# One layer: differential attention, bidirectional gated linear recurrence, gated convolutional feed-forward network

A Trainium2 kernel in Tile, and a series of changes to it. Each change is traced through the code, then its result is given.

The kernel runs one layer over 1024 positions of width 1024, and `hgrn` handles one recurrence head in eight chunks of 128 positions. The tile `A` holds each chunk's 128-by-128 weights: the diagonal comes from the product of `kd` and `q`, and seven levels with `hh` from 1 to 64 fill the rest. At each level ScalarE builds `X` from halves of `K`, TensorE multiplies it with `Y` into a two-bank PSUM tile from `self.B()`, and VectorE merges that tile into `A` under level `l` of `msk`, while VectorE and GpSimd fold the gates into `K`, `Y` and `F`. Level `l` of `msk` is 1 for pairs of positions in one aligned group of 2^(l+1) but in different halves of it. The `po` matmuls then read `A`, `Y` and the chunk states `St`, and Tile orders the engines by the accesses to each tile.

## The inputs

The reference program's inputs, by name, type and shape:

~~~text
x: float32 [1, 1024, 1024]
p: float32 [1, 1, 1024, 256]
positions: int32 [1, 1024]
norm_mix_g: float32 [1, 1024]
w_in: float32 [1, 1024, 4096]
lam_q1: float32 [1, 64]
lam_k1: float32 [1, 64]
lam_q2: float32 [1, 64]
lam_k2: float32 [1, 64]
da_subln_g: float32 [1, 128]
hg_lb_gamma: float32 [2, 2, 512]
hg_norm_g: float32 [1, 128]
w_out: float32 [1, 1024, 1024]
norm_ffn_g: float32 [1, 1024]
w_ffn_gate: float32 [1, 1024, 2816]
w_ffn_up: float32 [1, 1024, 2816]
ffn_conv_w: float32 [1, 3, 2816]
ffn_conv_b: float32 [1, 2816]
w_ffn_down: float32 [1, 2816, 1024]
norm_ple_g: float32 [1, 1024]
w_ple: float32 [1, 256, 1024]
w_ple_gate: float32 [1, 1024, 1024]
final_norm_g: float32 [1024]
~~~

## The kernel

This version passes the check below. Parts that the changes do not touch are left out, as marked.

~~~python
from contextlib import ExitStack, nullcontext
import numpy as np
import concourse.bass as bass
from concourse import mybir
F32 = mybir.dt.float32
F32R = mybir.dt.float32r
I32 = mybir.dt.int32
U8 = mybir.dt.uint8
AF = mybir.ActivationFunctionType
ALU = mybir.AluOpType
AX = mybir.AxisListType
PSUM = bass.MemoryType.PSUM
P = 128
S = 1024
D = 1024
NS = S // P
EPS = 1e-6
LAMBDA_INIT = 0.2
TAIL = "tail"
BLOCKS = ("a11", "a12", "a22", "s3", "s1", "s4", "s2", "a21")
SYNC = mybir.DependencyInfo(mybir.DependencyClass.Sync, mybir.DependencyReason.DATA)
D_FF = 2816
NF = D_FF // P
MAGIC = 12582912.0
SPILLED = (0, 1, 2, 4, 5, 6)
_PI_DIGITS = "3.14159265358979323846264338327950288419716939937510582097494459230781640628620899"
def _turn_parts(scale):
    from decimal import Decimal, getcontext
    getcontext().prec = 70
    c = Decimal(scale) / (2 * Decimal(_PI_DIGITS))
    c -= int(c)
    c1 = round(c * 2**13)
    r = c - Decimal(c1) / 2**13
    c2 = round(r * 2**26)
    r -= Decimal(c2) / 2**26
    return c1 / 2.0**13, c2 / 2.0**26, float(np.float32(float(r)))
def _constants():
# ... lines 38 to 41 left out
    cst[:, 128:] = inv_freq[None, :]
    msk = np.zeros((P, 8, P), np.float32)
    i = np.arange(P)
    for l in range(7):
        b = i >> l
        msk[:, l, :] = ((b[:, None] >> 1) == (b[None, :] >> 1)) & (b[:, None] != b[None, :])
    msk[:, 7, :] = np.eye(P, dtype=np.float32)
    return cst, msk
def vw(ap, dims, off=0):
    return bass.AP(ap.tensor, ap.offset + off, [list(ap.ap[0])] + [list(d) for d in dims])
def f32(ap):
    return ap.bitcast(F32)
class Net:
    def __init__(self, ctx, tc, t):
# ... lines 56 to 59 left out
        g = self.g = ctx.enter_context(tc.tile_pool(name="g", bufs=1))
        self.psD = ctx.enter_context(tc.tile_pool(name="psD", bufs=2, space=PSUM))
        self.psB = ctx.enter_context(tc.tile_pool(name="psB", bufs=2, space=PSUM))
        self.psE = ctx.enter_context(tc.tile_pool(name="psE", bufs=4, space=PSUM))
        self.psS = ctx.enter_context(tc.tile_pool(name="psS", bufs=2, space=PSUM))
        self.pool_d = ctx.enter_context(tc.tile_pool(name="d", bufs=9))
        self.pool_w = ctx.enter_context(tc.tile_pool(name="w", bufs=6))
        self.pool_raw = ctx.enter_context(tc.tile_pool(name="raw", bufs=3))
        self.pool_c = ctx.enter_context(tc.tile_pool(name="c", bufs=15))
        self.pool_s = ctx.enter_context(tc.tile_pool(name="s", bufs=4))
        pool_dram = ctx.enter_context(tc.tile_pool(name="dram", bufs=1, space=bass.MemoryType.DRAM))
        self.xd = [pool_dram.tile([P, D], F32, name=f"xd{i}") for i in range(NS)]
        self.od = [pool_dram.tile([P, S], F32, name=f"od{i}") for i in range(8)]
        self.ed = [pool_dram.tile([P, D], F32, name=f"ed{i}") for i in range(NS)]
        self.md = [pool_dram.tile([P, 8, 512], F32, name=f"md{i}") for i in range(NF // 2)]
    def n(self, s):
        self.uid += 1
        return f"{s}{self.uid}"
    def d(self, shape, dt=F32, name="d"):
        return self.pool_d.tile([P] + shape, dt, tag="d", name=self.n(name))
    def w(self, shape, name="w"):
        return self.pool_w.tile([P] + shape, F32R, tag="w", name=self.n(name))
    def raw(self, shape):
        return self.pool_raw.tile([P] + shape, F32, tag="raw", name=self.n("raw"))
    def full(self, pool, tag, shape, dt, name, **kw):
        t = pool.tile([P, 1024], dt, tag=tag, name=self.n(name), **kw)
        n = int(np.prod(shape))
        if n < 1024:
            t = t[:, 0:n]
        if len(shape) == 1:
            return t
        d = "abcdef"[:len(shape)]
        return t.rearrange("p (%s) -> p %s" % (" ".join(d), " ".join(d)), **dict(zip(d, shape)))
    def c(self, shape, dt=F32, name="c"):
        return self.full(self.pool_c, "c", shape, dt, name)
    def c2(self, shape, dt=F32, name="e"):
        return self.full(self.pool_c2, "c2", shape, dt, name)
    def small(self, k, tag="sm", dt=F32, bufs=4):
        return self.pool_s.tile([P, k], dt, tag=f"{tag}{k}", name=self.n(tag), bufs=bufs)
    def D(self):
        return self.psD.tile([P, 512], F32, tag="D", name=self.n("D"))
    def B(self):
        return self.psB.tile([P, 1024], F32, tag="B", name=self.n("B"))
    def Sm(self):
        return self.psS.tile([P, 512], F32, tag="S", name=self.n("S"))
    def split(self, src, mk, lo_eng=None, hi_eng=None):
        nc = self.nc
        hi, lo = mk(), mk()
        self.split_into(hi, lo, src, lo_eng, hi_eng)
        return hi, lo
    def split_into(self, hi, lo, src, lo_eng=None, hi_eng=None):
        nc = self.nc
        if hi_eng is None:
            nc.scalar.activation(hi, src, AF.Copy)
        else:
            hi_eng.tensor_copy(hi, src)
        (lo_eng or nc.vector).tensor_tensor(out=lo, in0=src, in1=f32(hi), op=ALU.subtract)
    def mm3(self, out, terms, new=True):
        n = len(terms)
        for i, ((ah, al), (bh, bl)) in enumerate(terms):
            for j, (a, b) in enumerate(((ah, bh), (ah, bl), (al, bh))):
                m = self.nc.tensor.matmul(out, a, b, start=new and i == 0 and j == 0, stop=i == n - 1 and j == 2,
                                      skip_group_check=not new)
        return m.ins
    def store(self, out, in_):
        self.stores.append(self.nc.sync.dma_start(out=out, in_=in_).ins)
    def load(self, out, in_, free=False):
        n = self.lag
        with self.after(self.prev if self.prev is not None else self.stores[-n] if len(self.stores) >= n and not free else None):
            i = self.nc.sync.dma_start(out=out, in_=in_).ins
        self.loaded = i
        if self.serial:
            self.prev = i
    def after(self, i):
        return self.tc.issue_after(i) if i is not None else nullcontext()
# ... lines 135 to 148 left out
    def norm_tile(self, x, gb, tag, out=None, scratch=None):
        nc = self.nc
        xs = out if out is not None else self.c([1024])
        ssq = self.small(1, tag + "q")
        nc.scalar.activation(xs if scratch is None else scratch, x, AF.Square, accum_out=ssq)
        v = self.small(1, tag + "v")
        nc.vector.tensor_scalar(v, ssq, -0.5 / D, -0.5 * EPS, ALU.mult, ALU.add)
        r = self.rsq(v, 1, tag)
        nc.vector.scalar_tensor_tensor(xs, x, r, gb, ALU.mult, ALU.mult)
        return xs
    def new_hT(self):
        return [[[self.d([4, 512], F32R, "hT") for _ in range(2)] for _ in range(2)] for _ in range(2)]
    def put_hT(self, hT, xs, s):
        nc = self.nc
        half, o = s // 4, (s % 4) * 128
        for dg in range(2):
            ps = self.Sm()
            for j in range(4):
                k = dg * 4 + j
                nc.tensor.transpose(ps[:, j * 128:(j + 1) * 128], xs[:, k * 128:(k + 1) * 128], self.ident)
            hi, lo = hT[half][dg]
            pv = ps.rearrange("p (j s) -> p j s", j=4)
            self.split_into(hi[:, :, o:o + 128], lo[:, :, o:o + 128], pv)
    def hT_l(self, hT, k, s):
        hi, lo = hT[s // 4][k // 4]
        o = (s % 4) * 128
        return hi[:, k % 4, o:o + 128], lo[:, k % 4, o:o + 128]
    def hT_r(self, hT, k, half):
        hi, lo = hT[half][k // 4]
        return hi[:, k % 4, :], lo[:, k % 4, :]
    def setup(self):
        nc, t, g = self.nc, self.t, self.g
        cst = g.tile([P, 136], F32, name="cst")
        nc.scalar.dma_start(out=cst, in_=t["cst"])
        self.ident = cst[:, 0:128]
        self.invf = cst[:, 128:136]
        self.gb = self.gb_load("norm_mix_g")
        z = self.small(P, "warm", bufs=1)
        nc.gpsimd.memset(z, 0.0)
        ps = self.Sm()
        for _ in range(18):
            nc.tensor.matmul(ps[:, 0:128], z, z, start=True, stop=True)
    def setup2(self):
        nc, t, g = self.nc, self.t, self.g
        self.msk = g.tile([P, 8, P], U8, name="msk")
        mf = self.c([8, P])
        nc.sync.dma_start(out=mf, in_=t["msk"])
        nc.gpsimd.tensor_copy(self.msk, mf)
        st = self.c([P])
        nc.gpsimd.memset(st, 0.0)
        nc.sync.dma_start(out=st[0:66, :], in_=t["ffn_conv_w"].rearrange("o j (f p) -> (o j f) p", p=P))
        nc.sync.dma_start(out=st[66:88, :], in_=t["ffn_conv_b"].rearrange("o (f p) -> (o f) p", p=P))
# ... lines 201 to 204 left out
        ps = self.Sm()
        nc.tensor.transpose(ps[:, 0:128], st, self.ident)
        cols = self.cols = g.tile([P, P], F32, name="cols")
        nc.vector.tensor_copy(cols, ps[:, 0:128])
        self.cw = lambda j, f: cols[:, j * 22 + f: j * 22 + f + 1]
        self.cb = lambda f: cols[:, 66 + f: 67 + f]
        self.norm_g = cols[:, 105:106]
        self.ple_g = lambda k: cols[:, 106 + k:107 + k]
        self.subln = g.tile([P, 1], F32, name="subln")
        nc.vector.tensor_scalar(self.subln, cols[:, 104:105], 1.0 - LAMBDA_INIT, None, ALU.mult)
# ... lines 215 to 225 left out
        self.lb = g.tile([P, 2, 4], F32, name="lb")
        self.lb1 = g.tile([P, 2, 4], F32, name="lb1")
# ... lines 228 to 234 left out
        ls = self.small(2, "lam")
        nc.vector.tensor_reduce(ls, vw(lam, [[128, 2], [1, 64]]), AX.X, ALU.add)
        nc.scalar.activation(ls, ls, AF.Exp)
        self.nlam = g.tile([P, 1], F32, name="nlam")
        nc.vector.tensor_tensor(out=self.nlam, in0=ls[:, 1:2], in1=ls[:, 0:1], op=ALU.subtract)
        nc.vector.tensor_scalar(self.nlam, self.nlam, -LAMBDA_INIT, None, ALU.add)
    def setup_rotary(self):
# ... lines 242 to 245 left out
        pf = wk[:, 512:640]
        nc.gpsimd.memset(pf, 0.0)
        nc.sync.dma_start(out=pi[0:8, :], in_=t["positions"].rearrange("o (t p) -> (o t) p", p=P))
        v.tensor_copy(pf[0:8, :], pi[0:8, :])
        ps = self.Sm()
        nc.tensor.transpose(ps[:, 0:128], pf, self.ident)
        pos = wk[:, 640:648]
        v.tensor_copy(pos, ps[:, 0:8])
        cnt = [0]
        def T():
            cnt[0] += 64
            return wk[:, cnt[0] - 64:cnt[0]]
        def rnd(dst, src):
            v.tensor_scalar(dst, src, MAGIC, MAGIC, ALU.add, ALU.subtract)
        ang, a, r, acc, sml, q = T(), T(), T(), T(), T(), T()
        v.tensor_tensor(out=ang.rearrange("p (t f) -> p t f", t=8), in0=vw(pos, [[1, 8], [0, 8]]),
                        in1=vw(self.invf, [[0, 8], [1, 8]]), op=ALU.mult)
        inv2pi = float(np.float32(0.15915494309189535))
        first = True
        for e in (22, 11, 0):
            c1, c2, c3 = _turn_parts(2 ** e)
# ... lines 267 to 278 left out
            v.scalar_tensor_tensor(sml, a, c2, sml, ALU.mult, ALU.add)
            first = False
        v.scalar_tensor_tensor(sml, ang, inv2pi, sml, ALU.mult, ALU.add)
        rnd(q, acc)
# ... lines 283 to 285 left out
        for shift, nm in ((0.25, "cos16"), (0.0, "sin16")):
# ... lines 287 to 291 left out
            tab = g.tile([P, 8, 2, 8], F32, name=nm)
# ... lines 293 to 301 left out
        def load(n):
            for s in range(len(xts), min(n, NS)):
                xts.append(self.c2([1024], name="x"))
                self.load(out=xts[s], in_=x[0, s * P:(s + 1) * P, :])
# ... lines 306 to 315 left out
    def wcols(self, w, c0, n=128):
        hi, lo = self.w([8, n]), self.w([8, n])
        raw = self.raw([8, n])
        self.load(out=raw, in_=w[:, c0:c0 + n].rearrange("(k p) c -> p k c", p=P), free=True)
        self.split_into(hi, lo, raw, self.nc.gpsimd)
        return hi, lo
    def wpair(self, w, ca, cb, mk=None, first_eng=None):
        out = []
        for kg in range(2):
            mk = mk or (lambda: self.w([4, 256]))
            hi, lo = mk(), mk()
            raw = self.raw([4, 256])
            for j, c0 in enumerate((ca, cb)):
                self.load(out=raw[:, :, j * 128:(j + 1) * 128],
                                       in_=w[kg * 512:(kg + 1) * 512, c0:c0 + 128].rearrange("(k p) c -> p k c", p=P), free=True)
            self.split_into(hi, lo, raw, self.nc.gpsimd if kg or first_eng is None else first_eng)
            out += [(hi[:, k, :], lo[:, k, :]) for k in range(4)]
        return out
    def wrows(self, w, r0, c0, nk, mk=None, lo_eng=None):
        out = []
        for kp in range(0, nk, 2):
            mk = mk or (lambda: self.w([2, 512]))
            hi, lo = mk(), mk()
            raw = self.raw([2, 512])
            self.load(out=raw, in_=w[r0 + kp * P:r0 + (kp + 2) * P, c0:c0 + 512].rearrange("(k p) c -> p k c", p=P))
            self.split_into(hi, lo, raw, lo_eng or self.nc.gpsimd)
            out += [(hi[:, k, :], lo[:, k, :]) for k in range(2)]
        return out
    def hg_in(self, h, st):
        t = {}
        def cols(i, name):
            hi, lo = self.wcols(self.t["w_in"][0], 1536 + 512 * i + h * 128)
            yield
            dst = t[i] = self.c([1024], name=name)
            for half in range(2):
                ps = self.D()
                self.mm3(ps, [((hi[:, k, :], lo[:, k, :]), self.hT_r(self.hT, k, half)) for k in range(8)])
                self.nc.vector.tensor_copy(dst[:, half * 512:half * 512 + 512], ps)
                yield 5.2
            if i == 2:
                self.hg_gates(h, t, st)
        return [cols(0, "q"), cols(1, "F"), cols(2, "F")]
    def hg_gates(self, h, t, st):
        nc = self.nc
        q, F = t[0], [t[1], t[2]]
        K = [self.c([1024], name="K") for _ in range(2)]
        for z in range(2):
            nc.scalar.activation(K[z], F[z], AF.Sigmoid, scale=-1.0)
            nc.scalar.activation(F[z], F[z], AF.Sigmoid)
        for z in range(2):
            nc.vector.tensor_scalar(K[z], K[z], self.lb1[:, z, h:h + 1], None, ALU.mult)
            nc.vector.tensor_scalar(F[z], F[z], self.lb1[:, z, h:h + 1], self.lb[:, z, h:h + 1], ALU.mult, ALU.add)
        st.extend([K, F, q])
    def hg_in_v(self, h, st):
        nc, w, hT = self.nc, self.t["w_in"][0], self.hT
        wp = self.wpair(w, 3072 + h * 128, 3584 + h * 128)
        yield
        v, gs = self.c([8, 128], name="v"), self.c([8, 128], name="gs")
        for s2 in range(4):
            ps = self.D()
            for j in range(2):
                s = s2 * 2 + j
                self.mm3(ps[:, j * 256:(j + 1) * 256], [(self.hT_l(hT, k, s), wp[k]) for k in range(8)])
            pv = ps.rearrange("p (j z c) -> p j z c", j=2, z=2)
            o2 = slice(2 * s2, 2 * s2 + 2)
            nc.scalar.activation(v[:, o2, :], pv[:, :, 0, :], AF.Copy)
            nc.scalar.activation(gs[:, o2, :], pv[:, :, 1, :], AF.Copy)
            yield 5.2
        sg = self.c([8, 128], name="sg")
        nc.scalar.activation(sg, gs, AF.Sigmoid)
        nc.gpsimd.tensor_tensor(out=gs, in0=gs, in1=sg, op=ALU.mult)
        st.extend([v, gs])
    def hgrn(self, h, st):
        nc = self.nc
        K, F, q = st[:3]
        kd = self.c2([1024], name="kd")
        nc.gpsimd.tensor_tensor(out=kd, in0=K[0], in1=K[1], op=ALU.add)
        Y = self.pool_d.tile([P, 2, 1024], F32, tag="Y", name=self.n("Y"), bufs=1)
        for z in range(2):
            nc.vector.tensor_tensor(out=Y[:, 1 - z, :], in0=F[z], in1=q, op=ALU.mult)
        A = self.c2([8, 128], name="A")
        ps = self.B()
        for c in range(8):
            sl = slice(c * 128, c * 128 + 128)
            nc.tensor.matmul(ps[:, sl], kd[:, sl], q[:, sl], start=True, stop=True)
        nc.vector.tensor_tensor(out=A, in0=ps.rearrange("p (c t) -> p c t", c=8),
                                in1=vw(self.ident, [[0, 8], [1, 128]]), op=ALU.mult)
        yield 3.0
        for l in range(7):
            hh = 1 << l
            n = 1024 // hh
            nb = 512 // hh
            ps = self.B()
            X = self.c2([1024], name="X")
            for z in range(2):
                nc.scalar.activation(vw(X, [[2 * hh, nb], [1, hh]], z * hh), vw(K[z], [[2 * hh, nb], [1, hh]], z * hh),
                                     AF.Copy)
            for c in range(8):
                nc.tensor.matmul(ps[:, c * 128:(c + 1) * 128], X[:, c * 128:(c + 1) * 128],
                                 vw(Y, [[2 * hh, 64 // hh], [1024 + hh, 2], [1, hh]], c * 128), start=True, stop=True)
            kf = vw(K[0], [[2 * hh, nb], [1, hh]])
            nc.vector.tensor_tensor(out=kf, in0=kf, in1=vw(F[0], [[2, nb], [0, hh]], 1), op=ALU.mult)
            kb = vw(K[1], [[2 * hh, nb], [1, hh]], hh)
            nc.gpsimd.tensor_tensor(out=kb, in0=kb, in1=vw(F[1], [[2, nb], [0, hh]]), op=ALU.mult)
            yf = vw(Y, [[2 * hh, nb], [1, hh]], 1024 + hh)
            nc.vector.tensor_tensor(out=yf, in0=yf, in1=vw(F[0], [[2, nb], [0, hh]]), op=ALU.mult)
            yb = vw(Y, [[2 * hh, nb], [1, hh]])
            nc.vector.tensor_tensor(out=yb, in0=yb, in1=vw(F[1], [[2, nb], [0, hh]], 1), op=ALU.mult)
            for z in range(2):
                nc.gpsimd.tensor_tensor(out=F[z][:, 0:n // 2], in0=vw(F[z], [[2, n // 2]]),
                                        in1=vw(F[z], [[2, n // 2]], 1), op=ALU.mult)
            nc.vector.copy_predicated(A, vw(self.msk, [[0, 8], [1, 128]], l * 128),
                                      ps.rearrange("p (c t) -> p c t", c=8))
            yield 4.0
        dec = self.small(16, "dec")
        for z in range(2):
            nc.vector.tensor_copy(dec[:, z * 8:z * 8 + 8], F[z][:, 0:8])
        yield "v"
        v, gs = st[3:]
        St, kvs = [self.c2([8, 128], name="St") for _ in range(2)], []
        for z in range(2):
            ps = self.B()
            KT = self.c2([8, 128], name="KT")
            for c in range(z, z + 7):
                nc.tensor.transpose(ps[:, c * 128:(c + 1) * 128], K[z][:, c * 128:(c + 1) * 128], self.ident)
            nc.scalar.activation(KT[:, z:z + 7, :],
                                 ps[:, z * 128:(z + 7) * 128].rearrange("p (c t) -> p c t", c=7), AF.Copy)
            kvs.append(self.B())
            for c in range(z, z + 7):
                nc.tensor.matmul(kvs[z][:, c * 128:(c + 1) * 128], KT[:, c, :], v[:, c, :], start=True, stop=True)
            yield 3.5
        for i in range(7):
            for z in range(2):
                c, to = (i, i + 1) if z == 0 else (7 - i, 6 - i)
                kvc = kvs[z][:, c * 128:(c + 1) * 128]
                if i == 0:
                    nc.vector.tensor_copy(St[z][:, to, :], kvc)
                else:
                    nc.vector.scalar_tensor_tensor(St[z][:, to, :], St[z][:, c, :], dec[:, z * 8 + c:z * 8 + c + 1],
                                                   kvc, ALU.mult, ALU.add)
        yield 4.0
        po = self.B()
        for c in range(8):
            sl = slice(c * 128, c * 128 + 128)
            nc.tensor.matmul(po[:, sl], A[:, c, :], v[:, c, :], start=True, stop=False)
            if c > 0:
                nc.tensor.matmul(po[:, sl], Y[:, 1, sl], St[0][:, c, :], start=False, stop=(c == 7))
            if c < 7:
                nc.tensor.matmul(po[:, sl], Y[:, 0, sl], St[1][:, c, :], start=False, stop=True)
        yield 5.0
        o = self.c2([8, 128], name="o")
        sq = self.c2([8, 128], name="sq")
        oT = self.oT[4 + h] = (self.c2 if 4 + h in SPILLED else self.c)([1024], name="oT")
        pov = po.rearrange("p (c t) -> p c t", c=8)
        halves = [slice(0, 4), slice(4, 8)]
        rs = []
        for hs in halves:
            nc.scalar.activation(sq[:, hs, :], pov[:, hs, :], AF.Square)
# ... lines 474 to 478 left out
        for i, hs in enumerate(halves):
            nc.vector.tensor_tensor(out=o[:, hs, :], in0=o[:, hs, :], in1=vw(rs[i], [[1, 4], [0, 128]]), op=ALU.mult)
        yield 8.0
        yield TAIL
        for half in range(2):
            ps = self.Sm()
            for j in range(4):
                nc.tensor.transpose(ps[:, j * 128:(j + 1) * 128], o[:, half * 4 + j, :], self.ident)
            nc.scalar.activation(oT[:, half * 512:half * 512 + 512], ps, AF.Copy, scale=self.norm_g)
        yield 0.9
# ... lines 489 to 504 left out
    def da_qk(self, h, out, mk=None):
        nc, w = self.nc, self.t["w_in"][0]
        wp = self.wpair(w, h * 128, 512 + h * 128, mk, self.nc.gpsimd if mk is None else self.nc.vector)
        yield
        qk = [self.c([4, 2, 128], name="qk") for _ in range(2)]
        for s2 in range(4):
# ... lines 511 to 514 left out
            pv = ps.rearrange("p (s z c) -> p s z c", s=2, z=2)
            o = slice(2 * (s2 % 2), 2 * (s2 % 2) + 2)
            nc.scalar.activation(qk[s2 // 2][:, o, 0, :], pv[:, :, 0, :], AF.Copy, scale=0.125)
            nc.scalar.activation(qk[s2 // 2][:, o, 1, :], pv[:, :, 1, :], AF.Copy)
            yield 5.2
        tmp = self.c([2, 2, 4, 4, 16])
        for half in range(2):
            t = qk[half]
            X = vw(t, [[256, 4], [64, 4], [1, 16]])
            tm = tmp[:, half]
            for i in range(2):
                nc.gpsimd.tensor_tensor(out=tm[:, i], in0=X, in1=vw(self.rot[i], [[16, 4], [0, 4], [1, 16]], half * 64),
                                        op=ALU.mult)
            nc.vector.tensor_tensor(out=vw(t, [[256, 4], [64, 4], [1, 8]]), in0=tm[:, 0, :, :, 0:8],
                                    in1=tm[:, 1, :, :, 8:16], op=ALU.subtract)
            nc.vector.tensor_tensor(out=vw(t, [[256, 4], [64, 4], [1, 8]], 8), in0=tm[:, 0, :, :, 8:16],
                                    in1=tm[:, 1, :, :, 0:8], op=ALU.add)
        yield "late"
        for z in range(2):
            hi, lo = self.c([1024], F32R, "qkT"), self.c([1024], F32R, "qkT")
            for half in range(2):
                ps = self.D() if mk is None else self.Sm()
                for j in range(4):
                    nc.tensor.transpose(ps[:, j * 128:(j + 1) * 128], qk[half][:, j, z, :], self.ident)
                sl = slice(half * 512, half * 512 + 512)
                self.split_into(hi[:, sl], lo[:, sl], ps)
            out.append((hi, lo))
        yield 1.8
    def attn(self, h, qkT, v):
# ... lines 544 to 547 left out
        def score(qt):
# ... lines 549 to 555 left out
            scs = [self.B() for _ in range(2)]
            qq = slice(qt * 128, qt * 128 + 128)
            mm = None
            for n in range(2):
                kk = slice(n * 512, n * 512 + 512)
                for j, (a, b) in enumerate(((0, 0), (0, 1), (1, 0))):
                    for m in (1, 0):
                        pr = slice(m * 64, m * 64 + 64)
                        with self.after(mm), self.tc.high_priority(offset=200):
                            first = mm is None
                            mm = nc.tensor.matmul(scs[m][:, kk], qs[a][pr, qq], ks[b][pr, kk], start=j == 0, stop=j == 2).ins
                        if first and self.last_exp is not None:
                            self.tc.add_manual_dep(mm, self.last_exp.name, SYNC, reason="both maps at once")
            for m in range(2):
                sc = scs[m]
                nc.vector.tensor_reduce(nm[:, m:m + 1], sc, AX.X, ALU.max, negate=True)
                em = self.c2([1024], name="e")
                self.last_exp = nc.scalar.activation(em, sc, AF.Exp, bias=nm[:, m:m + 1],
# ... lines 574 to 580 left out
        def av(qt):
# ... lines 582 to 585 left out
            for kk in range(2):
                ps = self.Sm()
                for i in range(4):
                    k = kk * 4 + i
                    nc.tensor.transpose(ps[:, i * 128:(i + 1) * 128], e[:, k * 128:(k + 1) * 128], self.ident)
                nc.scalar.activation(wT[:, kk * 4:kk * 4 + 4, :].rearrange("p k q -> p (k q)"), ps, AF.Copy)
            po = self.Sm()
            for k in range(8):
                nc.tensor.matmul(po[:, 0:128], wT[:, k, :], v[:, k, :], start=(k == 0), stop=(k == 7))
            nc.scalar.activation(o[:, j, :], po[:, 0:128], AF.Square, accum_out=ssq[:, j:j + 1])
            nc.scalar.activation(o[:, j, :], po[:, 0:128], AF.Copy)
        def fin_norm(half):
            o, ssq, s0 = halves[half]
            v4 = self.small(4, "atv")
            nc.vector.scalar_tensor_tensor(v4, s0, -0.5 * EPS, s0, ALU.mult, ALU.mult)
            nc.vector.scalar_tensor_tensor(v4, ssq, -0.5 / 128, v4, ALU.mult, ALU.add)
            r = self.rsq(v4, 4, "at")
            nc.gpsimd.tensor_tensor(out=o, in0=o, in1=vw(r, [[1, 4], [0, 128]]), op=ALU.mult)
        def fin_tr(half):
            o = halves[half][0]
            ps = self.Sm()
            for j in range(4):
                nc.tensor.transpose(ps[:, j * 128:(j + 1) * 128], o[:, j, :], self.ident)
            nc.scalar.activation(oT[:, half * 512:half * 512 + 512], ps, AF.Copy, scale=self.subln)
        for i in range(8):
# ... lines 611 to 628 left out
    def wout(self, r0, n, mk=None, lo_eng=None):
        return self.wrows(self.t["w_out"][0], r0, n * 512, 4, mk, lo_eng)
    def spill(self, i):
        if i in SPILLED:
            self.store(out=self.od[i], in_=self.oT[i])
            self.oT[i] = None
    def head(self, t, i, sl):
        for o in range(0, sl.stop - sl.start, 512):
            hi, lo = t[:, 0, o:o + 512], t[:, 1, o:o + 512]
            if self.oT[i] is None:
                if o == 0:
                    raw = self.raw([sl.stop - sl.start])
                    self.load(out=raw, in_=self.od[i][:, sl])
                self.split_into(hi, lo, raw[:, o:o + 512])
            else:
                self.split_into(hi, lo, self.oT[i][:, sl.start + o:sl.start + o + 512])
    def out_piece(self, s, n, wp, sp):
        ps = self.D()
        sl = slice(s * 128, s * 128 + 128)
        self.mm3(ps, [((sp[k][0][:, sl], sp[k][1][:, sl]), wp[k]) for k in range(4)])
        xs = self.xr[s][:, n * 512:n * 512 + 512]
        self.nc.vector.tensor_tensor(out=xs, in0=ps, in1=xs, op=ALU.add)
    def out_a(self):
# ... lines 652 to 654 left out
        for k in range(4):
            if k == 3:
                yield "heads"
            t = self.d([2, 1024], F32R, name="osp")
            self.head(t, k, slice(0, 1024))
            sp.append((t[:, 0, :], t[:, 1, :]))
        self.load_x()
# ... lines 662 to 668 left out
    def w2(self, shape, dt=F32R):
        return self.pool_w2.tile([P] + shape, dt, tag="w2", name=self.n("w2"))
    def ct(self, shape, dt=F32, name="ct"):
        return self.pool_ct.tile([P] + shape, dt, tag="ct", name=self.n(name))
    def wf(self, shape):
        return self.pool_w.tile([P] + shape, F32, tag="w", name=self.n("wf"))
    def out_b(self):
        nc = self.nc
        gb = self.gb_load("norm_ffn_g", self.wf([1024]))
        wps = [self.wout(512, 0, lo_eng=nc.vector),
               self.wout(512, 1, lambda: self.w2([2, 512]))]
        sp = None
        self.T = {}
        wg, wu = self.t["w_ffn_gate"][0], self.t["w_ffn_up"][0]
        mkr = lambda: self.raw([4, 256])
        self.ahead = []
        self.pin = None
        for s in range(NS):
            if s % 4 == 0:
                sl = slice(s * 128, s * 128 + 512)
                sp = []
                for k in range(4):
                    o = self.c([2, 512], F32R, "osp")
                    self.head(o, 4 + k, sl)
                    sp.append(o)
            for n in range(2):
                ps = self.D()
                cs = slice((s % 4) * 128, (s % 4) * 128 + 128)
                self.out_mm = self.mm3(ps, [((sp[k][:, 0, cs], sp[k][:, 1, cs]), wps[n][k]) for k in range(4)])
                xs = self.xr[s][:, n * 512:n * 512 + 512]
# ... lines 699 to 701 left out
            if s == 7:
                raws = self.s_raw(wu, 0, lambda: self.c([4, 256]))
            if s:
                self.put_T(self.xr[s - 1], s - 1)
            if s == 4:
                self.ahead.append(self.unit(wg, 0, self.banks_ds, mkr, self.gate_done(0), True))
            if s in (5, 7):
                next(self.ahead[0])
        b = self.unit(wu, 0, self.banks_b, None, self.up_done(0, True), True, raws)
        self.ahead.append(b)
        next(b)
        self.put_T(self.xr[7], 7)
        next(b)
        u = self.unit(wg, 1, self.banks_ds, None, self.gate_done(1), True,
                      self.s_raw(wg, 256, lambda: self.w2([4, 256], F32)))
        next(u)
        next(u)
# ... lines 719 to 732 left out
    def t_put(self, name, src, o, lo_eng):
        for k0, nk, hi, lo in self.T[name]:
            self.split_into(hi[:, :, o:o + 128], lo[:, :, o:o + 128], src[:, k0:k0 + nk, :], lo_eng)
    def t_k(self, name, k):
        for k0, nk, hi, lo in self.T[name]:
            if k0 <= k < k0 + nk:
                return hi[:, k - k0, :], lo[:, k - k0, :]
    def put_T(self, y, s):
        nc, v, p = self.nc, self.nc.vector, self.nc.gpsimd
        o = (s % 4) * 128
        pv = []
        for dg in range(2):
            ps = self.Sm()
            for j in range(4):
                k = dg * 4 + j
                self.turned = nc.tensor.transpose(ps[:, j * 128:(j + 1) * 128], y[:, k * 128:(k + 1) * 128], self.ident).ins
            pv.append(ps.rearrange("p (j s) -> p j s", j=4))
        if s == 0:
            for nm in ("b11", "b21", "t3"):
                self.t_new(nm)
        if s == 4:
            for nm in ("b22", "t1", "t2", "t4"):
                self.t_new(nm)
        os = slice(o, o + 128)
        b11, b21 = [[f32(part[i][:, :, os]) for part in self.T["t3"]] for i in (2, 3)]
        if s < 4:
            raw = y.rearrange("p (i k s) -> p i k s", i=2, k=4)
            for j, to in ((0, b11), (1, b21)):
                nc.scalar.activation(raw[:, j], pv[j], AF.Copy)
                for i in range(2):
                    nc.sync.dma_start(out=to[i], in_=raw[:, j, 2 * i:2 * i + 2, :])
            self.t_put("b11", pv[0], o, None)
            self.t_put("b21", pv[1], o, None)
# ... lines 766 to 770 left out
        for i in range(2):
            k = slice(2 * i, 2 * i + 2)
            v.tensor_tensor(out=t1[:, k, :], in0=pv[0][:, k, :], in1=b11[i], op=ALU.subtract)
        nc.scalar.activation(t3, pv[0], AF.Copy)
# ... lines 775 to 779 left out
        for i in range(2):
            k = slice(2 * i, 2 * i + 2)
            p.tensor_tensor(out=t4[:, k, :], in0=b21[i], in1=t2[:, k, :], op=ALU.subtract)
        self.t_put("t2", t2, o, p)
# ... lines 784 to 786 left out
    def load_x(self):
        nc, t = self.nc, self.t
        self.xr = []
        for i in range(8):
            xt = self.c([1024], name="x")
            self.load(out=xt, in_=t["x"][0, i * 128:(i + 1) * 128, :])
            self.xr.append(xt)
    def gb_load(self, name, gb=None):
        if gb is None:
            gb = self.c([1024], name="gb")
        a = self.t[name]
        if len(a.shape) == 1:
            a = a.rearrange("(o d) -> o d", o=1)
        if self.stores:
            self.load(out=gb, in_=a.to_broadcast([P, D]))
        else:
            self.nc.scalar.dma_start(out=gb, in_=a.to_broadcast([P, D]))
        return gb
    def s_raw(self, w, c0, mk):
        raws = [mk(), mk()]
        for i in range(2):
            self.load(out=raws[i], in_=w[i * 512:(i + 1) * 512, c0:c0 + 256].rearrange("(k p) c -> p k c", p=P))
        return raws
    def s_ops(self, w, c0, mk, raws=None):
        nc, v, p = self.nc, self.nc.vector, self.nc.gpsimd
        raws = raws or self.s_raw(w, c0, mk)
        a11, a12, a21, a22 = [raws[i][:, :, j * 128:j * 128 + 128] for j in range(2) for i in range(2)]
# ... lines 814 to 831 left out
        return get
    def unit(self, w, j, banks, mk, done, early=False, raws=None):
        nc, v = self.nc, self.nc.vector
        get = self.s_ops(w, j * 256, mk, raws)
        def mult(bank, sn, tn, new):
            st = get(sn)
            self.mm3(bank, [((st[:, 0, k, :], st[:, 1, k, :]), self.t_k(tn, k)) for k in range(4)], new)
        mu = self.c([2, 512], name="mu")
        m1, u = mu[:, 0], mu[:, 1]
        bk = banks()
        mult(bk[0], "a11", "b11", True)
        nc.scalar.activation(m1, bk[0], AF.Copy)
        yield
        out = [self.c([1024], name="ag") for _ in range(2)]
        c11, c12, c21, c22 = [out[f][:, n * 512:n * 512 + 512] for f in range(2) for n in range(2)]
        def m2():
            with self.after(self.out_mm if raws is None and early else None):
                mult(bk[0], "a12", "b21", False)
            done("c11", out, bk[0])
        if early:
            m2()
            yield
        mult(bk[1], "s2", "t2", True)
        v.tensor_tensor(out=u, in0=m1, in1=bk[1], op=ALU.add)
        yield
# ... lines 857 to 873 left out
    def banks_b(self):
        return [self.psE.tile([P, 512], F32, tag="E", name=self.n("E")) for _ in range(4)]
    def banks_ds(self):
        return [self.D(), self.D(), self.Sm(), self.Sm()]
    def conv(self, f, a):
        nc, v = self.nc, self.nc.vector
        c = self.c([1024], name="cv")
        nc.scalar.activation(c, a, AF.Identity, bias=self.cb(f), scale=self.cw(1, f))
        v.scalar_tensor_tensor(c[:, 1:1024], a[:, 0:1023], self.cw(0, f), c[:, 1:1024], ALU.mult, ALU.add)
        v.scalar_tensor_tensor(c[:, 0:1023], a[:, 1:1024], self.cw(2, f), c[:, 0:1023], ALU.mult, ALU.add)
        nc.scalar.activation(c, c, AF.Gelu)
        self.gates[f] = c
    def gate_done(self, j):
        def f(what, out, bank):
            if what == "c11":
                self.nc.scalar.activation(out[0][:, 0:512], bank, AF.Copy)
            else:
                self.conv(2 * j + int(what == "c2"), out[int(what == "c2")])
        return f
    def up_done(self, j, early=False):
        nc, v = self.nc, self.nc.vector
        def f(what, out, bank):
# ... lines 896 to 950 left out
    def op_of(self, src, lo_eng):
        t = self.d([2, 2, 512], F32R, "op")
        self.split_into(t[:, 0], t[:, 1], src, lo_eng)
        return t
    def down_w(self, u, i, j, r):
        w = self.t["w_ffn_down"][0]
        r0 = 2 * u * P
        self.load(out=r, in_=w[r0:r0 + 512, j * 512:j * 512 + 512].rearrange("(k i p) c -> i p k c", i=2, p=P)[i])
        return r
    def down_m(self, u, nm, r):
        for k in range(2):
            with self.after(self.prev):
                self.nc.sync.dma_start(out=r[:, k, :], in_=self.md[u + k][:, BLOCKS.index(nm), :])
        return r
    def down_blocks(self, u, first=False):
        v = self.nc.vector
        have = {}
        sums = dict(t1=("b12", "b11", "b11"), t3=("b22", "b12", "b12"), t2=("b22", "t1", None), t4=("b21", "t2", "b21"))
        def room(nm):
            if nm[0] in "as":
                return self.c([2, 512], name="mb")
            if first and nm in ("b11", "b21"):
                return self.raw([2, 512])
            if nm in ("b11", "b22", "b12") and (first or nm != "b12"):
                return self.w2([2, 512], F32)
            return self.wf([2, 512])
# ... lines 977 to 989 left out
        def op(nm):
            return self.op_of(get(nm), v)
# ... lines 992 to 1005 left out
        def op(nm):
            if nm not in have:
                have[nm] = self.op_of(get(nm), self.nc.vector)
            return have[nm]
        return get, op
    def down_mult(self, bank, parts, new):
        for q, (s, tt) in enumerate(parts):
            for i in range(4):
                sl = slice(i * 128, i * 128 + 128)
                self.mm3(bank[i], [((s[:, 0, k, sl], s[:, 1, k, sl]), (tt[:, 0, k, :], tt[:, 1, k, :]))
                                   for k in range(2)], new and q == 0)
                if q == len(parts) - 1:
                    yield i
    def down_chunk(self, blocks, kinds, acc, rest=None, last=None):
        v = self.nc.vector
        X, Y = kinds
        def add(to, bank):
            v.tensor_tensor(out=to, in0=bank, in1=to, op=ALU.add)
        def xq(i, r, c):
            return self.xr[4 * r + i][:, c * 512:c * 512 + 512]
        def mult(bank, sn, tn, new, extra=None):
            parts = [(rest(extra[0]), rest(extra[1]))] if rest and extra else []
            parts += [(op(sn), op(tn)) for _, op in blocks]
            return self.down_mult(bank, parts, new)
        def ask(*names):
            for nm in names:
                for get, _ in blocks:
                    get(nm)
# ... lines 1034 to 1130 left out
    def ple(self):
        nc, t, v = self.nc, self.t, self.nc.vector
        self.prev = self.loaded
        def gate(s, hl, r, mid=None):
# ... lines 1135 to 1153 left out
            for i, (c0, c1) in enumerate(((0, 512), (512, 768), (768, 1024))):
                ns, half, o = slice(c0, c1), c0 // 512, slice(c0 % 512, c0 % 512 + c1 - c0)
                ps = self.psE.tile([P, 512], F32, tag="E", name=self.n("E"))
# ... lines 1157 to 1172 left out
        def turned():
            return self.psE.tile([P, 512], F32, tag="E", name=self.n("E")) if early[0] else self.Sm()
        early = [True]
        def rms(s):
            ssq, vh = self.small(1, "plq"), self.small(1, "plv")
            nc.scalar.activation(self.c([1024], name="sq"), self.xr[s], AF.Square, accum_out=ssq)
            v.tensor_scalar(vh, ssq, -0.5 / D, -0.5 * EPS, ALU.mult, ALU.add)
            return self.rsq(vh, 1, "pl")
# ... lines 1181 to 1198 left out
    def run(self, g):
        for _ in g:
            pass
    def build(self):
# ... lines 1203 to 1206 left out
        with tc.tile_pool(name="xa", bufs=8) as px:
# ... lines 1208 to 1215 left out
                def load(i):
                    while i < len(items) and isinstance(items[i], str):
                        i += 1
                    if i < len(items) and i not in ready:
                        ready.add(i)
                        next(items[i])
# ... lines 1222 to 1282 left out
            def fill(mark=None, t=1e9):
                while t > 0:
                    c = next(f, mark)
                    if c == mark:
                        return
                    if isinstance(c, float):
                        t -= c
# ... lines 1290 to 1309 left out
        with tc.tile_pool(name="xb", bufs=4) as pw2, tc.tile_pool(name="xt", bufs=4) as pct:
# ... lines 1311 to 1316 left out
def tile_net(ctx, tc, t):
    Net(ctx, tc, t).build()
_INS = ["x", "p", "positions", "norm_mix_g", "w_in", "lam_q1", "lam_k1", "lam_q2", "lam_k2", "da_subln_g",
        "hg_lb_gamma", "hg_norm_g", "w_out", "norm_ffn_g", "w_ffn_gate", "w_ffn_up", "ffn_conv_w", "ffn_conv_b",
        "w_ffn_down", "norm_ple_g", "w_ple", "w_ple_gate", "final_norm_g"]
def kernel(**inputs):
# ... lines 1323 to 1329 left out
    for name, a in feed.items():
        arrays[f"in_{name}"] = a
        t[name] = nc.dram_tensor(f"in_{name}", a.shape, mybir.dt.from_np(a.dtype), kind="ExternalInput").ap()
    t["out"] = nc.dram_tensor("out_0", (1, S, D), F32, kind="ExternalOutput").ap()
# ... lines 1334 to 1339 left out
~~~

## The check

Each version is built for the chip and then run in the instruction-level simulator with its race detector on. The run must end, and the outputs must be finite and agree with the reference within bounds. A version can fail by a data race (a PSUM bank conflict among them), a semaphore race, a deadlock, NaN or inf, wrong values, a read of memory that it has not written, or a refusal by the build. The simulator fills memory that was never written with NaN and refuses most reads of bytes that still belong to an earlier tile. Tile gives a tile its slot at its first write; tiles of one tag take their slots in the order in which the code first writes them, while other ready work may be reordered; a deadlock over slots is found when the kernel is built.

## Change 1, to the kernel above

~~~diff
--- before.py
+++ after.py
@@ -385,6 +385,12 @@
         nc.scalar.activation(sg, gs, AF.Sigmoid)
         nc.gpsimd.tensor_tensor(out=gs, in0=gs, in1=sg, op=ALU.mult)
         st.extend([v, gs])
+    def squares(self, ps, x, y, n, off=False):
+        for c in range(8):
+            for b in range(128 // n):
+                o = c * 128 + b * n
+                t = o + (n if b == 0 else -n) if off else o
+                self.nc.tensor.matmul(ps[b * n:(b + 1) * n, t:t + n], x[:, o:o + n], y(t, n), start=True, stop=True)
     def hgrn(self, h, st):
         nc = self.nc
         K, F, q = st[:3]
@@ -395,11 +401,12 @@
             nc.vector.tensor_tensor(out=Y[:, 1 - z, :], in0=F[z], in1=q, op=ALU.mult)
         A = self.c2([8, 128], name="A")
         ps = self.B()
-        for c in range(8):
-            sl = slice(c * 128, c * 128 + 128)
-            nc.tensor.matmul(ps[:, sl], kd[:, sl], q[:, sl], start=True, stop=True)
-        nc.vector.tensor_tensor(out=A, in0=ps.rearrange("p (c t) -> p c t", c=8),
-                                in1=vw(self.ident, [[0, 8], [1, 128]]), op=ALU.mult)
+        self.squares(ps, kd, lambda o, n: q[:, o:o + n], 64)
+        pc = ps.rearrange("p (c t) -> p c t", c=8)
+        for b in range(128 // 64):
+            pb = slice(b * 64, b * 64 + 64)
+            nc.vector.tensor_tensor(out=A[pb, :, pb], in0=pc[pb, :, pb],
+                                    in1=vw(self.ident, [[0, 8], [1, 64]], b * 64)[pb], op=ALU.mult)
         yield 3.0
         for l in range(7):
             hh = 1 << l
@@ -410,9 +417,11 @@
             for z in range(2):
                 nc.scalar.activation(vw(X, [[2 * hh, nb], [1, hh]], z * hh), vw(K[z], [[2 * hh, nb], [1, hh]], z * hh),
                                      AF.Copy)
-            for c in range(8):
-                nc.tensor.matmul(ps[:, c * 128:(c + 1) * 128], X[:, c * 128:(c + 1) * 128],
-                                 vw(Y, [[2 * hh, 64 // hh], [1024 + hh, 2], [1, hh]], c * 128), start=True, stop=True)
+            if l < 6:
+                self.squares(ps, X, lambda o, n: vw(Y, [[2 * hh, n // (2 * hh)], [1024 + hh, 2], [1, hh]], o),
+                             32 if l < 5 else 64)
+            else:
+                self.squares(ps, X, lambda o, n: Y[:, o // 64 % 2, o:o + n], 64, True)
             kf = vw(K[0], [[2 * hh, nb], [1, hh]])
             nc.vector.tensor_tensor(out=kf, in0=kf, in1=vw(F[0], [[2, nb], [0, hh]], 1), op=ALU.mult)
             kb = vw(K[1], [[2 * hh, nb], [1, hh]], hh)
@@ -424,8 +433,13 @@
             for z in range(2):
                 nc.gpsimd.tensor_tensor(out=F[z][:, 0:n // 2], in0=vw(F[z], [[2, n // 2]]),
                                         in1=vw(F[z], [[2, n // 2]], 1), op=ALU.mult)
-            nc.vector.copy_predicated(A, vw(self.msk, [[0, 8], [1, 128]], l * 128),
-                                      ps.rearrange("p (c t) -> p c t", c=8))
+            for b in range(2):
+                pb, o = slice(b * 64, b * 64 + 64), (b if l < 6 else 1 - b) * 64
+                to, frm = A[pb, :, o:o + 64], ps.rearrange("p (c t) -> p c t", c=8)[pb, :, o:o + 64]
+                if l < 6:
+                    nc.vector.copy_predicated(to, vw(self.msk, [[0, 8], [1, 64]], l * 128 + o)[pb], frm)
+                else:
+                    nc.vector.tensor_copy(to, frm)
             yield 4.0
         dec = self.small(16, "dec")
         for z in range(2):
~~~

The change replaces the full 128-column matmuls into `ps` in `hgrn` with `squares` of 32 or 64, and fills `A` by 64-wide blocks. Two things are to be checked: whether every element of `ps` that `copy_predicated` reads has been written by `squares` for that `l`, and whether every block of `A` is written before the `po` matmuls read it.

For `l < 5` the call passes `n = 32`, so `squares` issues four matmuls per chunk into `ps[b * n:(b + 1) * n, t:t + n]`: four 32-by-32 diagonal squares, 4096 of the chunk's 16384 words. The merge of the same level reads `frm` over `pb = slice(b * 64, b * 64 + 64)` and 64 columns. At `l == 0` with `b == 0` that includes partitions 0 to 31 at columns 32 to 63, and partitions 32 to 63 at columns 0 to 31.

No matmul wrote those words into this `ps`. A tile of tag `B` takes two of the eight PSUM banks, so most tiles of the tag lie on bytes of an earlier tile. `msk` is 0 in those words, so the merge would put none of them into `A`; it is the simulator's rule on reads that is broken.

`A` itself is covered: the diagonal 64-wide blocks come from the product with `self.ident`, the other two from `tensor_copy` at `l == 6`, before `po`. The reads of `ps` in the levels below 5 come earlier, and they take memory that was never written for this tile.

Verdict: it reads memory that it has not written, or goes out of bounds.

Result: the version read memory that it had not written, or went out of bounds.

~~~text
RuntimeError: Attempt to read data for psum tensor B240_1589 (id: 81) accessed memory that's potentially conflicting with
  - B235_1565 (line 102, 
~~~

## Change 2, to the kernel above

~~~diff
--- before.py
+++ after.py
@@ -385,6 +385,12 @@
         nc.scalar.activation(sg, gs, AF.Sigmoid)
         nc.gpsimd.tensor_tensor(out=gs, in0=gs, in1=sg, op=ALU.mult)
         st.extend([v, gs])
+    def squares(self, ps, x, y, n, off=False):
+        for c in range(8):
+            for b in range(128 // n):
+                o = c * 128 + b * n
+                t = o + (n if b == 0 else -n) if off else o
+                self.nc.tensor.matmul(ps[b * n:(b + 1) * n, t:t + n], x[:, o:o + n], y(t, n), start=True, stop=True)
     def hgrn(self, h, st):
         nc = self.nc
         K, F, q = st[:3]
@@ -395,24 +401,27 @@
             nc.vector.tensor_tensor(out=Y[:, 1 - z, :], in0=F[z], in1=q, op=ALU.mult)
         A = self.c2([8, 128], name="A")
         ps = self.B()
-        for c in range(8):
-            sl = slice(c * 128, c * 128 + 128)
-            nc.tensor.matmul(ps[:, sl], kd[:, sl], q[:, sl], start=True, stop=True)
-        nc.vector.tensor_tensor(out=A, in0=ps.rearrange("p (c t) -> p c t", c=8),
-                                in1=vw(self.ident, [[0, 8], [1, 128]]), op=ALU.mult)
+        self.squares(ps, kd, lambda o, n: q[:, o:o + n], 64)
+        pc = ps.rearrange("p (c t) -> p c t", c=8)
+        for b in range(128 // 64):
+            pb = slice(b * 64, b * 64 + 64)
+            nc.vector.tensor_tensor(out=A[pb, :, pb], in0=pc[pb, :, pb],
+                                    in1=vw(self.ident, [[0, 8], [1, 64]], b * 64)[pb], op=ALU.mult)
         yield 3.0
         for l in range(7):
             hh = 1 << l
-            n = 1024 // hh
+            nf = 1024 // hh
             nb = 512 // hh
             ps = self.B()
             X = self.c2([1024], name="X")
             for z in range(2):
                 nc.scalar.activation(vw(X, [[2 * hh, nb], [1, hh]], z * hh), vw(K[z], [[2 * hh, nb], [1, hh]], z * hh),
                                      AF.Copy)
-            for c in range(8):
-                nc.tensor.matmul(ps[:, c * 128:(c + 1) * 128], X[:, c * 128:(c + 1) * 128],
-                                 vw(Y, [[2 * hh, 64 // hh], [1024 + hh, 2], [1, hh]], c * 128), start=True, stop=True)
+            if l < 6:
+                self.squares(ps, X, lambda o, n: vw(Y, [[2 * hh, n // (2 * hh)], [1024 + hh, 2], [1, hh]], o),
+                             32 if l < 5 else 64)
+            else:
+                self.squares(ps, X, lambda o, n: Y[:, o // 64 % 2, o:o + n], 64, True)
             kf = vw(K[0], [[2 * hh, nb], [1, hh]])
             nc.vector.tensor_tensor(out=kf, in0=kf, in1=vw(F[0], [[2, nb], [0, hh]], 1), op=ALU.mult)
             kb = vw(K[1], [[2 * hh, nb], [1, hh]], hh)
@@ -422,10 +431,16 @@
             yb = vw(Y, [[2 * hh, nb], [1, hh]])
             nc.vector.tensor_tensor(out=yb, in0=yb, in1=vw(F[1], [[2, nb], [0, hh]], 1), op=ALU.mult)
             for z in range(2):
-                nc.gpsimd.tensor_tensor(out=F[z][:, 0:n // 2], in0=vw(F[z], [[2, n // 2]]),
-                                        in1=vw(F[z], [[2, n // 2]], 1), op=ALU.mult)
-            nc.vector.copy_predicated(A, vw(self.msk, [[0, 8], [1, 128]], l * 128),
-                                      ps.rearrange("p (c t) -> p c t", c=8))
+                nc.gpsimd.tensor_tensor(out=F[z][:, 0:nf // 2], in0=vw(F[z], [[2, nf // 2]]),
+                                        in1=vw(F[z], [[2, nf // 2]], 1), op=ALU.mult)
+            n = 32 if l < 5 else 64
+            for b in range(128 // n):
+                pb, o = slice(b * n, b * n + n), (b if l < 6 else 1 - b) * n
+                to, frm = A[pb, :, o:o + n], ps.rearrange("p (c t) -> p c t", c=8)[pb, :, o:o + n]
+                if l < 6:
+                    nc.vector.copy_predicated(to, vw(self.msk, [[0, 8], [1, n]], l * 128 + o)[pb], frm)
+                else:
+                    nc.vector.tensor_copy(to, frm)
             yield 4.0
         dec = self.small(16, "dec")
         for z in range(2):
~~~

The change computes only square blocks of `ps` through `squares`, evacuates them into `A` in blocks of `n`, and renames the fold length to `nf`. Two things are to be checked: whether each block read from `ps` matches one that `squares` wrote for that `l`, and whether all of `A` is written before the `po` matmuls read it.

At levels 0 to 4 `squares` gets 32 and writes partitions and chunk columns `32b` to `32b + 31` for four values of `b`. The merge sets `n = 32` there too, and its `pb` and `o` name the same four squares. At level 5 both sides use 64 and the two diagonal blocks. At level 6 `off` gives `t = o + 64` for `b == 0` and `o - 64` for `b == 1`, and the merge takes columns from `(1 - b) * 64`: the same two blocks. Every word read was written, and since `msk` is 0 outside groups of 2^(l+1), no pair is lost. The fold uses `nf`, so setting `n` after it changes nothing there.

Per chunk, the first `tensor_tensor` writes both 64-wide diagonal blocks of `A` from 64-wide squares of `kd`. Levels 0 to 5 stay inside them. `tensor_copy` at level 6 writes the remaining two blocks without a mask, where `msk` is 1 throughout. The `po` matmuls read `A[:, c, :]` afterwards, ordered by Tile's dependency on `A`, and find all 16384 words written.

Verdict: it passes the check.

Result: the version passed the check.

## Change 3, to the kernel above

~~~diff
--- before.py
+++ after.py
@@ -385,6 +385,12 @@
         nc.scalar.activation(sg, gs, AF.Sigmoid)
         nc.gpsimd.tensor_tensor(out=gs, in0=gs, in1=sg, op=ALU.mult)
         st.extend([v, gs])
+    def squares(self, ps, x, y, n, off=False):
+        for c in range(8):
+            for b in range(128 // n):
+                o = c * 128 + b * n
+                t = o + (n if b == 0 else -n) if off else o
+                self.nc.tensor.matmul(ps[b * n:(b + 1) * n, t:t + n], x[:, o:o + n], y(t, n), start=True, stop=True)
     def hgrn(self, h, st):
         nc = self.nc
         K, F, q = st[:3]
@@ -424,8 +430,13 @@
             for z in range(2):
                 nc.gpsimd.tensor_tensor(out=F[z][:, 0:n // 2], in0=vw(F[z], [[2, n // 2]]),
                                         in1=vw(F[z], [[2, n // 2]], 1), op=ALU.mult)
-            nc.vector.copy_predicated(A, vw(self.msk, [[0, 8], [1, 128]], l * 128),
-                                      ps.rearrange("p (c t) -> p c t", c=8))
+            for b in range(2):
+                pb, o = slice(b * 64, b * 64 + 64), (b if l < 6 else 1 - b) * 64
+                to, frm = A[pb, :, o:o + 64], ps.rearrange("p (c t) -> p c t", c=8)[pb, :, o:o + 64]
+                if l < 6:
+                    nc.vector.copy_predicated(to, vw(self.msk, [[0, 8], [1, 64]], l * 128 + o)[pb], frm)
+                else:
+                    nc.vector.tensor_copy(to, frm)
             yield 4.0
         dec = self.small(16, "dec")
         for z in range(2):
~~~

The change adds an uncalled helper `squares` and merges `ps` into `A` by 64-wide blocks, with a plain `tensor_copy` at the last level. Two things are to be checked: whether `msk` is zero outside the 64-wide diagonal blocks for `l < 6`, and whether `msk` at `l == 6` is one throughout both blocks that `tensor_copy` overwrites.

`_constants` sets level `l` to 1 where `b >> 1` agrees and `b` differs, with `b = i >> l`. For `l < 6` agreement means one aligned group of at most 64 positions. An index below 64 and one from 64 up differ already in `i >> 6`, so both off-diagonal 64-wide blocks are 0 at levels 0 to 5. The two blocks that remain use partitions `pb` and mask columns from `l * 128 + o`, with `o = b * 64`, so each meets its own part of `msk`, and nothing is dropped.

At `l == 6`, `b` is 0 or 1 and `b >> 1` is 0 for all 128 positions. The mask is 1 exactly where one index is below 64 and the other is not. Those are the blocks at columns `(1 - b) * 64`, so a plain copy there equals a masked one, and the diagonal blocks are left alone.

The sources are complete: eight matmuls per level write all 128 partitions and 1024 columns of `ps`, and `A` was set in full by the product with `self.ident`.

Verdict: it passes the check.

Result: the version passed the check.

## Change 4, on top of change 3

~~~diff
--- before.py
+++ after.py
@@ -401,11 +401,12 @@
             nc.vector.tensor_tensor(out=Y[:, 1 - z, :], in0=F[z], in1=q, op=ALU.mult)
         A = self.c2([8, 128], name="A")
         ps = self.B()
-        for c in range(8):
-            sl = slice(c * 128, c * 128 + 128)
-            nc.tensor.matmul(ps[:, sl], kd[:, sl], q[:, sl], start=True, stop=True)
-        nc.vector.tensor_tensor(out=A, in0=ps.rearrange("p (c t) -> p c t", c=8),
-                                in1=vw(self.ident, [[0, 8], [1, 128]]), op=ALU.mult)
+        self.squares(ps, kd, lambda o, n: q[:, o:o + n], 64)
+        pc = ps.rearrange("p (c t) -> p c t", c=8)
+        for b in range(128 // 64):
+            pb = slice(b * 64, b * 64 + 64)
+            nc.vector.tensor_tensor(out=A[pb, :, pb], in0=pc[pb, :, pb],
+                                    in1=vw(self.ident, [[0, 8], [1, 64]], b * 64)[pb], op=ALU.mult)
         yield 3.0
         for l in range(7):
             hh = 1 << l
@@ -416,9 +417,10 @@
             for z in range(2):
                 nc.scalar.activation(vw(X, [[2 * hh, nb], [1, hh]], z * hh), vw(K[z], [[2 * hh, nb], [1, hh]], z * hh),
                                      AF.Copy)
-            for c in range(8):
-                nc.tensor.matmul(ps[:, c * 128:(c + 1) * 128], X[:, c * 128:(c + 1) * 128],
-                                 vw(Y, [[2 * hh, 64 // hh], [1024 + hh, 2], [1, hh]], c * 128), start=True, stop=True)
+            if l < 6:
+                self.squares(ps, X, lambda o, n: vw(Y, [[2 * hh, n // (2 * hh)], [1024 + hh, 2], [1, hh]], o), 64)
+            else:
+                self.squares(ps, X, lambda o, n: Y[:, o // 64 % 2, o:o + n], 64, True)
             kf = vw(K[0], [[2 * hh, nb], [1, hh]])
             nc.vector.tensor_tensor(out=kf, in0=kf, in1=vw(F[0], [[2, nb], [0, hh]], 1), op=ALU.mult)
             kb = vw(K[1], [[2 * hh, nb], [1, hh]], hh)
~~~

The change has `squares` compute only 64-wide blocks of `ps` and initialises only the 64-wide diagonal blocks of `A`. Two things are to be checked: whether the off-diagonal blocks of `A` are written before anything reads them, and whether at `l == 6` `squares` pairs each `X` block with the right half of `Y` and fills the blocks `tensor_copy` reads.

The first `tensor_tensor` writes `A[pb, :, pb]` for two values of `b`, reading exactly the 64-wide diagonal squares that `squares` made from `kd`. Levels 0 to 5 compute and merge only those positions. The two other blocks of `A` are written by `tensor_copy` at `l == 6`, and the first reader of `A[:, c, :]` is the `po` loop after it, which Tile orders behind these writes. No reader meets an unwritten block.

At `l == 6` with `b == 0`, `X[:, o:o + 64]` is stationary with `o = c * 128`, and `t = o + 64`. The lambda receives `t`, and `t // 64 % 2` is 1, so `Y[:, 1, t:t + 64]` streams in. The full-width pattern steps 1024 + 64 from `c * 128` for columns 64 to 127: the same words. With `b == 1`, `t = c * 128` selects `Y[:, 0, ...]`, as columns 0 to 63 did. The outputs fill partitions 0 to 63 at columns 64 to 127 and partitions 64 to 127 at columns 0 to 63, which are the blocks `frm` names through `(1 - b) * 64`. For `l < 6` a block starts on a multiple of `2 * hh`, so its operands are unchanged.

Verdict: it passes the check.

Result: the version passed the check.

## Change 5, on top of change 2

~~~diff
--- before.py
+++ after.py
@@ -401,12 +401,12 @@
             nc.vector.tensor_tensor(out=Y[:, 1 - z, :], in0=F[z], in1=q, op=ALU.mult)
         A = self.c2([8, 128], name="A")
         ps = self.B()
-        self.squares(ps, kd, lambda o, n: q[:, o:o + n], 64)
+        self.squares(ps, kd, lambda o, n: q[:, o:o + n], 32)
         pc = ps.rearrange("p (c t) -> p c t", c=8)
-        for b in range(128 // 64):
-            pb = slice(b * 64, b * 64 + 64)
+        for b in range(128 // 32):
+            pb = slice(b * 32, b * 32 + 32)
             nc.vector.tensor_tensor(out=A[pb, :, pb], in0=pc[pb, :, pb],
-                                    in1=vw(self.ident, [[0, 8], [1, 64]], b * 64)[pb], op=ALU.mult)
+                                    in1=vw(self.ident, [[0, 8], [1, 32]], b * 32)[pb], op=ALU.mult)
         yield 3.0
         for l in range(7):
             hh = 1 << l
~~~

The change narrows the first product in `hgrn` and the initialisation of `A` from 64-wide to 32-wide diagonal blocks. Two things are to be checked: whether the `copy_predicated` of 64-wide blocks at `l == 5` may target parts of `A` not written before, and whether its mask sets every element there, so that `A` is fully written before the `po` matmuls.

The first `tensor_tensor` now reads four 32-wide diagonal squares of `ps`, each written by `squares` with 32, and stores their products with `self.ident` in `A`. Levels 0 to 4 target the same four squares. So at `l == 5` each 64-wide `to` holds two written quarters and two unwritten ones, for example partitions 0 to 31 at columns 32 to 63. In `nc.vector.copy_predicated(to, ..., frm)` that block of `A` stands in the output's place, as in `nc.vector.tensor_copy(to, frm)`; the inputs are the mask and `frm`, and `squares` with 64 wrote all of `frm`. Old contents of `to` matter only where the mask is 0.

Level 5 of `msk` is 1 where `i >> 6` agrees and `i >> 5` differs. Inside a 64-wide block that is every element of the two unwritten quarters, and 0 falls only on the two diagonal quarters, already written. No unwritten word survives.

Per chunk, 4 × 1024 words come from the start, 4 × 1024 from level 5 and 2 × 4096 from `tensor_copy` at level 6. That is 16384, the whole of `A[:, c, :]`, before the `po` matmuls read it.

Verdict: it passes the check.

Result: the version passed the check.
